# A change to a kernel

A Trainium2 kernel in raw Bass. Each change is traced through the code before it is run; then its result is given, and at the end why.

## The inputs

From the reference program:

~~~python
D_MODEL = 1024
BATCH = 1
SEQ = 256
DEPTH = 1
PLE_DIM = 256
MLA_HEADS = 8
MLA_NOPE_DIM = 64
MLA_ROPE_DIM = 32
MLA_V_DIM = 64
Q_LORA_RANK = 384
KV_LORA_RANK = 256
SB_HEADS = 8
SB_HEAD_DIM = 64
MLA_WIDTH = MLA_HEADS * MLA_V_DIM
SB_WIDTH = SB_HEADS * SB_HEAD_DIM
MIX_WIDTH = MLA_WIDTH + SB_WIDTH
IN_SPLITS = (Q_LORA_RANK,
             Q_LORA_RANK + KV_LORA_RANK,
             Q_LORA_RANK + KV_LORA_RANK + MLA_ROPE_DIM,
             Q_LORA_RANK + KV_LORA_RANK + MLA_ROPE_DIM + SB_WIDTH,
             Q_LORA_RANK + KV_LORA_RANK + MLA_ROPE_DIM + 2 * SB_WIDTH)
IN_COLS = Q_LORA_RANK + KV_LORA_RANK + MLA_ROPE_DIM + 3 * SB_WIDTH
ROPE_THETA = 10000.0
Q_BLOCK = 128
N_EXPERTS = 32
TOP_K = 4
D_FF = 1024
SWIGLU_LIMIT = 7.0
SWIGLU_ALPHA = 1.702
EXPERT_BLOCK = 128
RMS_EPS = 1e-6
MAX_POS_OFFSET = 4096
N_ATTN_HEADS = 8
HEAD_DIM = 64
D_ATTN = N_ATTN_HEADS * HEAD_DIM
MOBA_BLOCK = 256
MOBA_TOPK = 3
Q_CHUNK = 16
N_BUCKETS = 32
MAX_DISTANCE = 128
def setup_inputs(seed=0):
    out = dict(first_inputs(seed))
    for name, value in second_inputs(seed + 1).items():
        if name != "x":
            out[name + "_2"] = value
    return out
def setup_inputs(seed=0):
    import zlib
    import numpy as np
    out = dict(_drawn_inputs(seed))
    spreads = {}
    factors = {'b_gu': 8.0,
     'b_dn': 8.0,
     'g_ple': 6.768,
     'b_r_2': 23.438,
     'b_i_2': 8.0,
     'b_conv_ffn_2': 3.468}
    for name, (base, spread) in spreads.items():
        noise = np.random.default_rng([zlib.crc32(name.encode()), seed]).standard_normal(out[name].shape)
        drawn = base * np.exp(spread * noise) if base else spread * noise
        out[name] = __import__('jax').numpy.asarray(drawn.astype(out[name].dtype))
    for name, factor in factors.items():
        out[name] = (out[name] * factor).astype(out[name].dtype)
    return out
~~~

## The kernel

This version passes the check below. Parts that the changes do not touch are left out, as marked.

~~~python
import math
from contextlib import ExitStack
import numpy as np
import concourse.bass as bass
from concourse import mybir
F32 = mybir.dt.float32
F32R = mybir.dt.float32r
I32 = mybir.dt.int32
U32 = mybir.dt.uint32
ALU = mybir.AluOpType
ACT = mybir.ActivationFunctionType
AX = mybir.AxisListType
P = 128
T = 256
D = 1024
KD = D // P
# ... lines 17 to 48 left out
class Events:
    def __init__(self, sem, **groups):
        self.sem, self.base, n = sem, {}, 0
        for name, k in groups.items():
            self.base[name] = n
            n += k
    def __getitem__(self, key):
        name, i = key
        return self.sem, self.base[name] + i + 1
class Steps:
    def __init__(self, sem):
        self.sem, self.n = sem, 0
# ... lines 61 to 67 left out
        self.full, self.out = full, out
        self.uses, self.next = [0] * 8, 0
# ... lines 70 to 79 left out
    def filled(self, use):
        return self.full[use[0]], use[1] + 1
    def emptied(self, use):
        return self.out[use[0]], use[1] + 1
def build_program(nc, I, out):
    ctx = ExitStack()
    with ctx:
        def sb(name, shape, dt=F32):
            return ctx.enter_context(nc.sbuf_tensor(name, shape, dt))
        def sem(name):
            return ctx.enter_context(nc.semaphore(name))
        def bc(ap, shape):
# ... lines 92 to 97 stand in the diff
        X = sb("X", [P, 2, KD, T], F32R)
        xin = (X[:, 0], X[:, 1])
        ident = sb("ident", [P, P])
        cols = sb("cols", [P, 272])
        msk = sb("msk", [P, 3, T])
        sm = sb("sm", [P, 320])
        wr = sb("wr", [P, KD, NE])
        gp = sb("gp", [P, KD])
        posi = sb("posi", [P, 2], I32)
        ps = ctx.enter_context(nc.psum_tensor("ps", [P, 8, 512], F32))
        skew = nc.dram_tensor("skew", [8, 16, 512], F32, kind="Internal").ap()
        def ar(off, *shape):
# ... lines 110 to 113 left out
            elif len(shape) == 3:
# ... lines 115 to 120 left out
        ss, rs = sm[:, 112:116], sm[:, 116:120]
        mx, rsum, onec, epsc = sm[:, 120:136], sm[:, 136:152], sm[:, 152:153], sm[:, 155:156]
        halfc = sm[:, 158:160]
# ... lines 124 to 156 left out
        S = [x.bitcast(F32) for x in Sr]
# ... lines 158 to 188 left out
        gmix, gffn = ar(9216, 1024), ar(10240, 1024)
# ... lines 190 to 229 left out
        loads, count, held = [], [0] * len(places), {}
# ... lines 231 to 305 left out
        SPL = (L_qk + L_a + L_v + L_uq + [L_ukv] + [L_o[j] for j in (2, 3, 0, 1)] + L_pg + L2_xr + L2_qk + L2_gr + L2_v + L2_o
               + L2_up + L2_dn)
        order = {n: s for s, n in enumerate(SPL)}
        s_land = [sem(f"s_land{i}") for i in range(len(places))]
        BK = Banks([sem(f"s_full{b}") for b in range(8)], [sem(f"s_out{b}") for b in range(8)])
        full, taken = BK.full, BK.out
        s_stage = [sem(f"s_stage{i}") for i in range(4)]
        (s_x0, s_x1, s_pos, s_inv, s_brt, s_oht, s_rel, s_wr, s_skew, s_bgu, s_bdn, s_p, s_gfin, s_B, s_wbd, s_gmix,
         s_gffn, s_end0, s_end1) = (
            sem("d_" + n) for n in ("x0", "x1", "pos", "inv", "brt", "oht", "rel", "wr", "skew", "bgu", "bdn", "p", "gfin",
                                    "B", "wbd", "gmix", "gffn", "out0", "out1"))
        s_x = [s_x0, s_x1]
        s_first, s_hi0, s_lo0 = sem("s_first_half"), sem("s_first_hi"), sem("s_first_lo")
# ... lines 319 to 330 stand in the diff
        wave = Events(sem("s_wave"), sin=1, cos=1)
        s_rel0, s_over = sem("s_rel_cleared"), sem("s_over")
        s_below, logs = sem("s_stick_minus_abs"), sem("s_stick_logs")
        sticks = sem("s_stick_sums")
        weights = sem("s_stick_weights")
        s_qr, s_kh = sem("s_q_roped"), sem("s_k_heads")
# ... lines 337 to 339 left out
        hsum = Events(sem("s_h"), ple=4)
# ... lines 341 to 350 left out
        s_bhi, s_blo, s_yhi = sem("s_bias_hi"), sem("s_bias_lo"), sem("s_y_hi")
        s_lam = sem("s_lam_log")
        s_set, s_end = sem("s_set"), sem("s_end")
        o_p, o_a, o_v, o_d = (sem(f"s_o{n}") for n in "pavd")
        s_sigm, s_hple = sem("s_ple_gate"), sem("s_h_scaled")
        s_xc, s_log_a = sem("s_conv"), sem("s_log_a")
# ... lines 357 to 363 stand in the diff
        take, takes = BK.take, BK.takes
        U_c3 = take()
        U_xT = takes(4)
        U_qk = takes(2)
        U_rs = take()
        U_qk += takes(2)
# ... lines 370 to 379 left out
        BK.next = 5
# ... lines 381 to 438 left out
        BK.next = 4
# ... lines 440 to 456 left out
        U_o2 = takes(2)
        U_mix = [takes(2) for _ in range(2)]
        U_aT = takes(2)
        U_fT = [takes(2) for _ in range(2)]
        U_cv = takes(44)
        U_dd = [takes(2) for _ in range(2)]
        pair_free, n_pair = {}, 0
        ends = {6: U_a[1][1], 8: U_v[1], 10: U_uq[1][1], 11: U_ukv[1][1], 15: U_o[1][1], 17: U_pg[1][0], 19: U_pg[1][1], 29: U_v2[1], 33: U_mix[1][1]}
# ... lines 465 to 468 left out
        ends.update({34 + i: U_cv[2 * i + 1] for i in range(22)})
        for s in range(56):
            if s in ends:
                pair_free[s] = BK.filled(ends[s])
            else:
                n_pair += 1
                pair_free[s] = (s_pair, n_pair)
        pair14 = pair_free[14]
# ... lines 477 to 482 stand in the diff
            return BK.filled(U_pp[1][1]) if n == L_pp else used_at[n]
# ... lines 484 to 492 stand in the diff
        def whole(use, n=512):
            return ps[:, use[0], 0:n]
        def in_two(use):
            return ps[:, use[0], :].rearrange("p (a b) -> p a b", a=2)
        def in_four(use):
            return ps[:, use[0], :].rearrange("p (a b) -> p a b", a=4)
# ... lines 499 to 505 left out
        def _(e):
# ... lines 507 to 510 left out
            for n, (dst, src, i, before, _) in enumerate(loads):
# ... lines 512 to 528 left out
                if before:
                    pass
                elif i == 12:
# ... lines 532 to 554 left out
        def _(e):
# ... lines 556 to 618 left out
            e.dma_start(gfin, bc(I["g_final"].rearrange("(a d) -> a d", a=1), [P, D])).then_inc(s_gfin, 16)
            e.memset(ar(3072, 1024), 0.0).then_inc(pool.sem, 1)
            e.wait_ge(s_gfin, 16)
            for n in range(2):
                c = slice(n * 512, (n + 1) * 512)
                for t in range(2):
                    e.wait_ge(*hsum["ple", 2 * n + t])
                    e.tensor_tensor(u[:, t, c], h[:, t, c], gfin[:, c], ALU.mult).then_inc(s_y, 1)
                if n == 0:
                    e.wait_ge(*pool["wz", 0])
                    for i, name in enumerate(("w_r_2", "w_i_2")):
# ... lines 630 to 633 left out
            for a in range(8):
                q = slice(16 * a, 16 * a + 16)
                e.dma_start(B0[q], bass.AP(skew.tensor, 255 - 16 * a, [[511, 16], [8192, 8], [1, P]])).then_inc(s_B, 16)
                e.dma_start(B1[q], bass.AP(skew.tensor, 127 - 16 * a, [[511, 16], [8192, 8], [1, T]])).then_inc(s_B, 16)
            e.dma_start(gmix, bc(I["g_post_mix_2"], [P, D])).then_inc(s_gmix, 16)
            e.dma_start(gffn, bc(I["g_post_ffn_2"], [P, D])).then_inc(s_gffn, 16)
# ... lines 640 to 648 left out
            e.tensor_tensor(ig, ig, tv, ALU.mult).then_inc(lru.sem, 1)
        @block.scalar
        def _(e):
            own = Steps(act_own)
            primed = [300]
            def prime(f):
                e.activation(sm[:, primed[0]:primed[0] + 1], onec, f)
# ... lines 656 to 663 stand in the diff
                k = slice(4 * half, 4 * half + 4)
                e.wait_ge(*((s_first, 16) if half == 0 else (s_land[0], 16)))
                e.activation(halved(0)[0][:, k], loads[0][0][:, k], ACT.Copy).then_inc((s_hi0, s_hi)[half], 1)
            def parts(stage_, uses, hi, nk, gain, ks=None):
                for k in ks or range(0, nk, 2):
                    b = uses[k // 2][0]
                    e.wait_ge(*BK.filled(uses[k // 2]))
                    for j in range(min(2, nk - k)):
                        x = e.activation(hi[:, k + j, :], ps[:, b, j * T:(j + 1) * T], ACT.Copy, scale=gain(k + j))
                    x.then_inc(x_hi.sem, 1)
            def root(n, c, size, last, src=None, bias=epsc):
                e.wait_ge(*last)
# ... lines 676 to 687 stand in the diff
            for half in range(2):
                parts("attn", U_xT, xin[0], KD, lambda k: col("g_attn", k), (4 * half,))
                first_split(half)
                parts("attn", U_xT, xin[0], KD, lambda k: col("g_attn", k), (4 * half + 2,))
            for t in range(2):
                e.wait_ge(s_x[t], 16)
                e.activation(u[:, t, :], h[:, t, :], ACT.Square, accum_out=ss[:, t:t + 1]).then_inc(squares.sem, 1)
                if t == 0:
                    split(1)
            root(2, 0, D, squares["attn", 1])
            def q_columns(i):
                e.wait_ge(*BK.filled(U_qk[i]))
                e.activation(qsT[:, 2 * i:2 * i + 2, :], in_two(U_qk[i]), ACT.Copy).then_inc(taken[U_qk[i][0]], 1)
# ... lines 701 to 724 left out
            for t in range(2):
                e.wait_ge(*BK.filled(U_a[t][0]))
                e.activation(prow[:, t, 0:384], whole(U_a[t][0], 384), ACT.Copy,
                             scale=r0[:, t:t + 1]).then_inc(taken[U_a[t][0][0]], 1)
            split(8)
            for a, b_ in ((0, 384), (384, 640)):
                for t in range(2):
                    c = 2 * (a > 0) + t
                    e.wait_ge(*BK.emptied(U_a[t][a > 0]))
                    e.activation(u[:, t, a:b_], prow[:, t, a:b_], ACT.Square,
                                 accum_out=ss[:, c:c + 1]).then_inc(squares.sem, 1)
# ... lines 736 to 739 left out
            e.wait_ge(*squares["c", 3])
            e.activation(R8, ps[0:8, U_rb[0], :], ACT.Copy).then_inc(taken[U_rb[0]], 1)
# ... lines 742 to 744 left out
            e.wait_ge(*pair_free[8])
            e.wait_ge(s_land[loads[SPL[10]][2]], 16 * loads[SPL[10]][4])
            e.activation(halved(10)[0][:, 0], loads[SPL[10]][0][:, 0], ACT.Copy).then_inc(s_hi10, 1)
            e.activation(halved(10)[0][:, 1], loads[SPL[10]][0][:, 1], ACT.Copy).then_inc(s_hi, 1)
            split(11)
            for t in range(2):
                e.wait_ge(*BK.filled(U_v[t]))
                e.activation(vs[:, t, :], whole(U_v[t]), ACT.Copy, scale=r0[:, t:t + 1]).then_inc(taken[U_v[t][0]], 1)
            e.wait_ge(sticks, 1)
            e.activation(L[:, 0:1024], L[:, 0:1024], ACT.Exp).then_inc(weights, 1)
            for t in range(2):
                for c in range(2):
                    e.wait_ge(*BK.filled(U_uq[t][c]))
                    e.wait_ge(*normed["c", 0])
                    e.activation(qrow[:, t, c * 384:(c + 1) * 384], whole(U_uq[t][c], 384), ACT.Copy,
                                 scale=rs[:, t:t + 1]).then_inc(taken[U_uq[t][c][0]], 1)
            split(12)
            for t in range(2):
                for c in range(2):
                    e.wait_ge(s_kh, 2 * t + c + 1)
                    src = ps[:, U_ukv[t][c][0], :].rearrange("p (h d) -> p h d", h=4)
                    e.activation(vh[:, t, 4 * c:4 * c + 4, :], src[:, :, 64:128], ACT.Copy,
                                 scale=rs[:, 2 + t:3 + t]).then_inc(taken[U_ukv[t][c][0]], 1)
            for dst, uses, banks in ((qT, U_hq, (1, 3)), (kT, U_hk, range(4))):
                for i in banks:
                    e.wait_ge(*BK.filled(uses[i]))
                    e.activation(dst[0:96, 2 * i:2 * i + 2, :], in_two(uses[i])[0:96],
                                 ACT.Copy).then_inc(taken[uses[i][0]], 1)
# ... lines 773 to 775 left out
            def weights_in(g):
                x = U_wl[g]
                e.wait_ge(*BK.filled(x))
                e.activation(Z[:, g * 512:(g + 1) * 512], whole(x), ACT.Copy).then_inc(taken[x[0]], 1)
# ... lines 780 to 789 left out
            for g in (3, 5):
                e.wait_ge(*BK.filled(U_wm[g]))
                e.activation(PT[:, g * 512:(g + 1) * 512], whole(U_wm[g]), ACT.Copy).then_inc(taken[U_wm[g][0]], 1)
            for t in range(2):
                e.wait_ge(*BK.emptied(U_so[t]))
                e.activation(junk_a[:, t, :], sbh[:, t, :], ACT.Square, accum_out=ss[:, 2 + t:3 + t]).then_inc(squares.sem, 1)
            root(2, 2, 512, squares["sb", 1])
            parts("sb", U_sT, X[:, 0, 4:8], 4, lambda k: col("g_out_sb", k))
            for t in range(2):
                e.wait_ge(*BK.emptied(U_mo[t]))
                e.activation(junk_a[:, t, :], mlh[:, t, :], ACT.Square, accum_out=ss[:, t:t + 1]).then_inc(squares.sem, 1)
# ... lines 801 to 805 left out
            e.activation(bgu2, braw, ACT.Copy).then_inc(s_bhi, 1)
            e.wait_ge(*h_o(0, 1))
            e.activation(junk_m, h[:, 0, :], ACT.Square, accum_out=ss[:, 0:1]).then_inc(squares.sem, 1)
            root(1, 0, D, squares["moe", 0])
            e.wait_ge(*BK.filled(U_uT[0][0]))
            e.activation(uTp[:, 0, :], whole(U_uT[0][0]), ACT.Copy).then_inc(taken[U_uT[0][0][0]], 1)
            def rows_hi(t, c):
                e.wait_ge(s_scale, t + 1)
                e.wait_ge(*pair14)
                e.activation(uhi[:, t, c].rearrange("q (i p) -> q i p", i=4), by_rows(h[:, t, c]), ACT.Copy,
                             scale=rs[:, t:t + 1]).then_inc(s_uhi, 1)
            rows_hi(0, slice(0, 512))
            e.wait_ge(*h_o(1, 1))
            e.activation(junk_m, h[:, 1, :], ACT.Square, accum_out=ss[:, 1:2]).then_inc(squares.sem, 1)
            e.wait_ge(*BK.filled(U_uT[1][0]))
            e.activation(uTp[:, 2, :], whole(U_uT[1][0]), ACT.Copy).then_inc(taken[U_uT[1][0][0]], 1)
# ... lines 822 to 826 left out
            def gather(j, i):
# ... lines 828 to 831 left out
                for a in range(2):
                    y = e.activation(xg[j % 2][:, 2 * i + a, :], ps[:, x[0], a * 256:(a + 1) * 256], ACT.Copy,
                                     scale=gp[:, 2 * i + a:2 * i + a + 1])
                y.then_inc(taken[x[0]], 1)
            def turn(x):
# ... lines 837 to 839 left out
                e.activation(actT[x % 2], ps[:, TB, :].rearrange("p (j m) -> p j m", j=4),
                             ACT.Copy).then_inc(taken[TB], 1)
            def gates(x):
                e.wait_ge(s_glu, x + 1)
                e.activation(sig, glu, ACT.Sigmoid, scale=1.702).then_inc(s_sig, 1)
            def place(i):
# ... lines 846 to 848 left out
                e.activation(GTr[i % 2], in_two(U_pT[i]), ACT.Copy).then_inc(taken[TB], 1)
            def down(x):
# ... lines 851 to 854 left out
                e.activation(yhi[x % 2], ps[:, DB, :], ACT.Copy, scale=gs[:, x:x + 1]).then_inc(s_yhi, 1)
            def more_rounds():
                with e.If(most >= CAP + 1):
                    e.wait_ge(s_set, 1 + 2 * MORE)
                    with e.Fori(0, MORE * NE) as r:
                        e.wait_ge(o_p, r * 6 + 1)
                        for k in range(KD):
                            e.activation(xo[:, k, :], ps[:, GB, k * CAP:(k + 1) * CAP], ACT.Copy,
                                         scale=gp[:, k:k + 1]).then_inc(o_a, 1)
                        e.wait_ge(o_p, r * 6 + 2)
                        e.activation(GTo, ps[:, DB, 0:T], ACT.Copy).then_inc(o_a, 1)
                        e.wait_ge(o_v, r * 14 + 11)
                        e.activation(sig, glu, ACT.Sigmoid, scale=1.702).then_inc(o_a, 1)
                        e.wait_ge(o_p, r * 6 + 4)
                        e.activation(actT[0], ps[:, TB, :].rearrange("p (j m) -> p j m", j=4), ACT.Copy).then_inc(o_a, 1)
                        e.wait_ge(o_p, r * 6 + 5)
                        e.activation(yb[0], ps[:, DB, :], ACT.Copy).then_inc(o_a, 1)
# ... lines 872 to 877 left out
            for x in range(1, NE):
# ... lines 879 to 891 left out
                if x == 2:
# ... lines 893 to 895 left out
                    e.activation(lam0, lam0, ACT.Exp, scale=-1.0).then_inc(own.sem, own.up())
# ... lines 897 to 901 left out
                if x == EMB - 1:
                    e.wait_ge(*BK.filled(U_pp0))
                    e.activation(pT, in_two(U_pp0), ACT.Copy).then_inc(taken[TB], 1)
                if x == EMB:
                    for t in range(2):
                        for n in range(2):
                            e.wait_ge(*BK.filled(U_pp[t][n]))
                            e.activation(pp[:, t, n * 512:(n + 1) * 512], ps[:, TB, :], ACT.Copy).then_inc(taken[TB], 1)
# ... lines 910 to 913 left out
            for c in range(2):
                x = U_y[1][c]
                e.wait_ge(*BK.filled(x))
                e.activation(h[:, 1, c * 512:(c + 1) * 512], whole(x), ACT.Copy).then_inc(taken[x[0]], 1)
            parts("ple", U_hT, xin[0], KD, lambda k: col("g_ple", k))
            split(17)
            for t in range(2):
                for n in range(2):
                    e.wait_ge(*h_moe(t, n))
                e.activation(junk[:, t, :], h[:, t, :], ACT.Square, accum_out=ss[:, t:t + 1]).then_inc(squares.sem, 1)
# ... lines 924 to 926 left out
            def gate_half(n):
                for t in range(2):
                    e.wait_ge(*BK.filled(U_pg[t][n]))
                    e.activation(u[:, t, n * 512:(n + 1) * 512], whole(U_pg[t][n]), ACT.Sigmoid,
                                 scale=rs[:, t:t + 1]).then_inc(taken[U_pg[t][n][0]], 1)
            e.wait_ge(*normed["gates", 0])
# ... lines 933 to 935 left out
            e.wait_ge(*pair_free[18])
# ... lines 937 to 941 left out
            for t in range(2):
                e.wait_ge(*hsum["ple", 2 + t])
                e.activation(junk[:, t, :], h[:, t, :], ACT.Square, accum_out=ss[:, t:t + 1]).then_inc(squares.sem, 1)
            root(2, 2, D, squares["fin", 1], ss[:, 0:2])
            split(22)
            for t in range(2):
                e.wait_ge(s_y, 3 + t)
                e.activation(junk[:, t, :], u[:, t, :], ACT.Square, accum_out=ss[:, 2 + t:3 + t]).then_inc(squares.sem, 1)
            root(2, 0, D, means["fin", 0], rs[:, 0:2])
            split(23)
            e.wait_ge(*normed["fin", 0])
            for t in range(2):
                e.activation(h[:, t, :], u[:, t, :], ACT.Copy, scale=rs[:, 2 + t:3 + t]).then_inc(s_hple, 1)
            for i in range(2):
                split(24 + i)
                e.wait_ge(*BK.filled(U_q2[i]))
                e.activation(q2[:, 2 * i:2 * i + 2, :], in_two(U_q2[i]), ACT.Copy).then_inc(taken[U_q2[i][0]], 1)
# ... lines 959 to 970 left out
            e.activation(tv, rg, ACT.Tanh, scale=-1.0).then_inc(s_tanh, 1)
# ... lines 972 to 988 left out
            for t in range(2):
                e.wait_ge(*BK.filled(U_v2[t]))
                e.activation(v2[:, t, :], whole(U_v2[t]), ACT.Copy, scale=rs[:, t:t + 1]).then_inc(taken[U_v2[t][0]], 1)
# ... lines 992 to 994 left out
            for c in range(4):
                e.wait_ge(s_lru, c + 1)
                e.activation(X[:, 0, 4 + c, :], xr[:, c, :], ACT.Copy).then_inc(x_hi.sem, 1)
            split(31)
            split(32)
            for k in (0, 2):
# ... lines 1001 to 1008 stand in the diff
                    e.activation(junk[:, t, n * 512:(n + 1) * 512], whole(uses[t][n]), ACT.Square,
                                 accum_out=ss[:, 2 * t + n:2 * t + n + 1]).then_inc(squares.sem, 1)
                    if n == 0:
                        half_mean(name, t)
            def square_h(t):
# ... lines 1014 to 1030 stand in the diff
                    for j in range(4):
                        k = 4 * i + j
# ... lines 1033 to 1039 stand in the diff
                if k < 7:
                    e.wait_ge(s_xfree, k + 1)
                elif k == 7:
                    e.wait_ge(*BK.filled(U_cv[43]))
                else:
                    e.wait_ge(s_fused, k - 7)
                e.activation(X[:, 0, k % 8, :], fT[:, k, :], ACT.Copy).then_inc(s_fhi, 1)
            for i in range(11):
                for half in range(2):
                    for m in range(2):
                        x = U_cv[4 * i + 2 * half + m]
# ... lines 1051 to 1060 left out
                        e.activation(tmp[y], ps[:, x[0], 0:T], ACT.Identity, scale=col("w_conv_ffn_2b", c),
                                     bias=col("b_conv_ffn_2", c)).then_inc(s_conv, 1)
                for m in range(2):
                    y = 4 * (i % 2) + m
                    e.wait_ge(*BK.emptied(U_cv[4 * i + 2 + m]))
                    e.activation(tmp[y + 2], tmp[y + 2], ACT.Gelu_apprx_tanh).then_inc(s_ggelu, 1)
            for k in range(22):
                if k + 6 < 22:
                    inner(k + 6)
                if k % 2 and 58 + k // 2 < len(SPL):
                    split(58 + k // 2)
            prime(ACT.Sqrt)
            for t in range(2):
                square_rows("end", t, U_dd)
                root_rows("end", t)
        @block.vector
        def _(e):
# ... lines 1078 to 1080 left out
            def split(s):
                hi, lo = halved(s)
                e.wait_ge(s_hi, s + 1)
                e.tensor_tensor(lo, loads[SPL[s]][0], hi.bitcast(F32), ALU.subtract).then_inc(s_lo, 1)
            def first_split(half):
                hi, lo = halved(0)
                k = slice(4 * half, 4 * half + 4)
                e.wait_ge((s_hi0, s_hi)[half], 1)
                e.tensor_tensor(lo[:, k], loads[0][0][:, k], hi[:, k].bitcast(F32),
                                ALU.subtract).then_inc((s_lo0, s_lo)[half], 1)
            def parts(stage_, uses, hi, lo, nk, gain, ks=None):
                for k in ks or range(0, nk, 2):
                    b = uses[k // 2][0]
                    e.wait_ge(*x_hi[stage_, k // 2])
# ... lines 1095 to 1098 left out
            def over_root(name, i, c, n):
                e.wait_ge(*roots[name, i])
                step(e.reciprocal(rs[:, c:c + n], rs[:, c:c + n]))
                e.wait_ge(*own.now())
            def columns_in(tile, use, event):
                e.wait_ge(*BK.filled(use))
                n = used[tile]
                e.tensor_copy(cols[:, col0[tile]:col0[tile] + n], whole(use, n)).then_inc(taken[use[0]], 1)
# ... lines 1107 to 1120 left out
            x.then_inc(normed.sem, 1)
# ... lines 1122 to 1145 left out
            e.tensor_copy(rsb1, whole(U_rs, T)).then_inc(taken[U_rs[0]], 1)
# ... lines 1147 to 1155 left out
            def rope(x1, x2, c, s_, tmp1, tmp2, last=None):
# ... lines 1157 to 1166 left out
                else:
                    x.then_inc(last, 1)
            for tile in range(3):
                e.wait_ge(*BK.filled(U_c[tile]))
                n = used[tile]
                e.tensor_copy(cols[:, col0[tile]:col0[tile] + n], whole(U_c[tile], n)).then_inc(taken[U_c[tile][0]], 1)
# ... lines 1173 to 1232 left out
            hi, lo = halved(10)
# ... lines 1234 to 1394 left out
            def gates(x):
# ... lines 1396 to 1499 left out
            for c in range(2):
                x = U_y[0][c]
                e.wait_ge(*BK.filled(x))
                e.tensor_copy(h[:, 0, c * 512:(c + 1) * 512], whole(x)).then_inc(taken[x[0]], 1)
# ... lines 1504 to 1507 left out
            e.wait_ge(*roots["ple", 0])
            e.reciprocal(rs[:, 0:2], rs[:, 0:2]).then_inc(normed.sem, 1)
# ... lines 1510 to 1524 left out
            e.wait_ge(*roots["fin", 0])
# ... lines 1526 to 1530 left out
            e.wait_ge(*squares["fin", 3])
            e.tensor_tensor(r2, r2, ss[:, 2:4], ALU.mult).then_inc(means.sem, 1)
            e.wait_ge(*roots["fin", 1])
# ... lines 1534 to 1539 left out
            e.tensor_scalar(dg[:, 1, :], ident[:, :], rs[:, 1:2], None, ALU.mult).then_inc(normed.sem, 1)
# ... lines 1541 to 1546 left out
            e.tensor_copy(rsb, whole(U_rsb, T)).then_inc(taken[U_rsb[0]], 1)
            e.wait_ge(*BK.emptied(U_rsb))
            for m in range(2):
                e.wait_ge(*BK.filled(U_xr[m]))
                e.tensor_tensor(xr[:, m, :], whole(U_xr[m], T), rsb, ALU.mult).then_inc(taken[U_xr[m][0]], 1)
# ... lines 1552 to 1619 left out
            for g, x in enumerate(U_w2):
                e.wait_ge(*BK.filled(x))
                e.tensor_copy(PT3[:, g * 512:(g + 1) * 512], whole(x)).then_inc(taken[x[0]], 1)
            e.wait_ge(exps2, 16)
            step(e.reciprocal(rsum, rsum))
# ... lines 1625 to 1629 left out
            for c in range(4):
                e.wait_ge(*x_hi["lru", c])
                e.tensor_tensor(X[:, 1, 4 + c, :], xr[:, c, :], X[:, 0, 4 + c, :].bitcast(F32),
                                ALU.subtract).then_inc(s_lrul, 1)
            e.wait_ge(*sums2_done)
            for t in range(2):
                rv = rsum[:, 8 * t:8 * t + 8].rearrange("p (s i) -> p i s", s=2)
                e.wait_ge(*BK.filled(U_o2[t]))
                e.tensor_tensor(o2[:, t, :].rearrange("p (i s d) -> p i s d", i=4, s=2),
                                ps[:, U_o2[t][0], :].rearrange("p (i s d) -> p i s d", i=4, s=2),
                                bc(rv.unsqueeze(3), [P, 4, 2, 64]), ALU.mult).then_inc(taken[U_o2[t][0]], 1)
            split(31)
            split(32)
            for k in (0, 2):
                x = U_aT[k // 2]
                e.wait_ge(*x_hi["aT", k // 2])
# ... lines 1646 to 1654 stand in the diff
                    gained(name, t, n, uses, gb)
            def add_rows(t, n, uses):
                x = uses[t][n]
                c = slice(n * 512, (n + 1) * 512)
                e.scalar_tensor_tensor(out=h[:, t, c], in0=u[:, t, c], scalar=rs[:, t:t + 1], in1=h[:, t, c], op0=ALU.mult,
# ... lines 1660 to 1682 stand in the diff
                    for j in range(4):
                        k = 4 * i + j
                        c = slice(t * P, (t + 1) * P)
                        y = e.scalar_tensor_tensor(out=X[:, 1, k, c], in0=ps[:, x[0], j * P:(j + 1) * P],
# ... lines 1687 to 1692 stand in the diff
                e.tensor_tensor(X[:, 1, k % 8, :], fT[:, k, :], X[:, 0, k % 8, :].bitcast(F32),
                                ALU.subtract).then_inc(s_flo, 1)
            for i in range(11):
                for half in range(2):
                    for m in range(2):
                        n = 4 * i + 2 * half + m
                        x = U_cv[n]
# ... lines 1700 to 1712 left out
                for m in range(2):
                    y = 4 * (i % 2) + m
                    e.wait_ge(*BK.emptied(U_cv[4 * i + m]))
                    e.wait_ge(s_ggelu, 2 * i + m + 1)
                    e.tensor_tensor(fT[:, 2 * i + m, :], tmp[y], tmp[y + 2], ALU.mult).then_inc(s_f, 1)
            for k in range(22):
                if k + 6 < 22:
                    inner(k + 6)
                if k % 2 and 58 + k // 2 < len(SPL):
                    split(58 + k // 2)
# ... lines 1723 to 1729 stand in the diff
        def _(e):
            def claim(use):
                if use[1]:
                    e.wait_ge(*BK.out_before(use))
            def mm3(o, x, w, start, stop, wide):
                pairs = ((x[0], w[0]), (x[0], w[1]), (x[1], w[0])) if wide else ((w[0], x[0]), (w[0], x[1]), (w[1], x[0]))
                for i, (l, r) in enumerate(pairs):
                    y = e.matmul(o, l, r, start=start and i == 0, stop=stop and i == 2)
                return y
# ... lines 1739 to 1746 left out
            def rows_in(s, ks, kk0, uses, x, k_first, k_last, width, n_cols, x_ready=None, by_tile=False, w_ready=None):
                hi, lo = halved(s)
                e.wait_ge(*(w_ready or lo_done(s)))
                ns = range(len(uses[0]))
                turns = [(i, k, t, (n,)) for t in range(2) for n in ns for i, k in enumerate(ks)] if by_tile else [
                    (i, k, t, ns) for i, k in enumerate(ks) for t in range(2)]
                for i, k, t, ns in turns:
                    if x_ready and t == 0:
                        e.wait_ge(*x_ready(k))
                    for n in ns:
                        use = uses[t][n]
                        c = slice(n * width, min((n + 1) * width, n_cols))
                        if k == k_first:
                            claim(use)
                        y = mm3(ps[:, use[0], 0:c.stop - c.start], [z[:, k, t * P:(t + 1) * P] for z in x],
                                (hi[:, kk0 + i, c], lo[:, kk0 + i, c]), k == k_first, k == k_last, True)
                        if k == k_last:
                            y.then_inc(full[use[0]], 1)
                return y
            def rows_part(s, ks, t, n, uses, x_ready, last):
                hi, lo = halved(s)
                e.wait_ge(*lo_done(s))
                use, c = uses[t][n], slice(n * 512, (n + 1) * 512)
# ... lines 1770 to 1776 left out
            def rows_first(s, ks, uses, x_hi_ready, x_ready, part_free):
                hi, lo = halved(s)
                e.wait_ge(s_hi, s + 1)
                for part, (z, w) in enumerate(((xin[0], hi), (xin[0], lo), (xin[1], hi))):
                    if part == 1:
                        e.wait_ge(*lo_done(s))
# ... lines 1783 to 1793 left out
            def columns_first(s, uses, ks, x_hi_ready, x_ready):
                hi, lo = halved(s)
                if 0 in ks:
                    e.wait_ge(s_hi, s + 1)
                for part, (w, z) in enumerate(((hi, xin[0]), (lo, xin[0]), (hi, xin[1]))):
                    if part == 1 and 0 in ks:
                        e.wait_ge(*lo_done(s))
                    for m in range(2):
                        c = slice(m * P, (m + 1) * P)
                        if part == 0 and 0 in ks:
                            claim(uses[m])
                        for k in ks:
                            if part == 0 and m == 0:
                                for token in x_hi_ready(k):
                                    e.wait_ge(*token)
                            if part == 2 and m == 0:
                                for token in x_ready(k):
                                    e.wait_ge(*token)
                            y = e.matmul(whole(uses[m], T), w[:, k, c], z[:, k, :], start=part == 0 and k == 0,
                                         stop=part == 2 and k == KD - 1)
                        if part == 2 and k == KD - 1:
                            y.then_inc(full[uses[m][0]], 1)
            def columns_in(s, m, ap, ks=range(KD), x_ready=None):
                hi, lo = halved(s)
# ... lines 1818 to 1824 left out
            def two_columns(s, use):
                e.wait_ge(*lo_done(s))
# ... lines 1827 to 1843 left out
            e.transpose(whole(U_c3, 8), stage[0:8, 3, :], ident[0:8, 0:8]).then_inc(full[U_c3[0]], 1)
# ... lines 1845 to 1848 left out
            hi, lo = halved(0)
            for m in range(2):
                c = slice(m * P, (m + 1) * P)
                for k in range(KD):
                    if m == 0 and k % 4 == 0:
                        e.wait_ge(*((s_lo0, 1) if k == 0 else lo_done(0)))
# ... lines 1855 to 1861 left out
            e.wait_ge(*normed["attn", 0])
# ... lines 1863 to 1867 left out
            for tile in range(3):
# ... lines 1869 to 1871 left out
                e.transpose(whole(U_c[tile], n), stage[0:n, tile, :], ident[0:n, 0:n]).then_inc(full[U_c[tile][0]], 1)
# ... lines 1873 to 1892 left out
            def a_rows(s, k, t, c):
                hi, lo = halved(s)
# ... lines 1895 to 1903 left out
            e.wait_ge(*lo_done(4))
# ... lines 1905 to 2132 left out
            def down(x):
                claim(U_dn[x])
                e.wait_ge(*BK.emptied(U_turn[x]))
                for kk in range(KD):
                    n, i, m = L_dn[x][kk]
                    w = slot(n, (m, D))[:, i]
                    if i == 0:
                        e.wait_ge(s_land[loads[n][2]], 16 * loads[n][4])
# ... lines 2141 to 2210 left out
            for x in range(1, NE):
# ... lines 2212 to 2247 left out
                if x == EMB:
                    w = slot(L_pp, (2, D))
                    e.wait_ge(*BK.emptied(U_pp0))
                    e.wait_ge(s_land[loads[L_pp][2]], 16 * loads[L_pp][4])
# ... lines 2252 to 2270 left out
            rows_in(18, range(0, 4), 0, pg1, xin, 0, 7, 512, 512).then_inc(s_pair, 1)
            e.wait_ge(*hsum["ple", 1])
# ... lines 2273 to 2276 left out
            e.wait_ge(*lo_done(20))
# ... lines 2278 to 2280 left out
            e.wait_ge(*hsum["ple", 3])
            for i in (2, 3):
                turned(U_yT[i], h, 2 * i, 2)
            columns_first(20, U_xr[0:2], range(4, 8), lambda k: [x_hi["fin2", k // 2 - 2]], yT_ready)
# ... lines 2285 to 2287 left out
            e.wait_ge(*normed["fin", 0])
# ... lines 2289 to 2307 left out
            rows_in(28, range(0, 4), 0, one_bank(U_v2), xin, 0, 7, 512, 512).then_inc(s_pair, 1)
            rows_in(29, range(4, 8), 0, one_bank(U_v2), xin, 0, 7, 512, 512)
# ... lines 2310 to 2312 left out
            weigh_values(PT3, v2, U_o2, U_w2)
            mix_ready = lambda k: BK.emptied(U_aT[k // 2]) if k < 4 else (s_lrul, k - 3)
            rows_in(30, (4, 5), 0, U_mix, xin, 4, 3, 512, 1024, mix_ready).then_inc(s_pair, 1)
            for i in range(2):
                claim(U_aT[i])
                for j in range(2):
                    for t in range(2):
                        e.wait_ge(*BK.emptied(U_o2[t]))
                        k = 2 * i + j
                        y = e.transpose(ps[:, U_aT[i][0], j * T + t * P:j * T + (t + 1) * P], o2[:, t, k * P:(k + 1) * P],
# ... lines 2323 to 2346 stand in the diff
                    x = U_cv[2 * i + m]
                    claim(x)
                    if i == 21 and m:
                        for k in range(7):
                            columns_in(34 + i, m, whole(x, T), (k,)).then_inc(s_xfree, 1)
                        columns_in(34 + i, m, whole(x, T), (7,)).then_inc(full[x[0]], 1)
                        continue
                    columns_in(34 + i, m, whole(x, T)).then_inc(full[x[0]], 1)
            turns = [(k, t, (0, 1)) for k in range(20) for t in range(2)] + [
                (k, t, (n,)) for t in range(2) for n in range(2) for k in (20, 21)]
            for k, t, ns in turns:
                s = 56 + k // 2
                hi, lo = halved(s)
                if t == 0:
                    e.wait_ge(*lo_done(s))
                    e.wait_ge(s_flo, k + 1)
                for n in ns:
                    x = U_dd[t][n]
                    c = slice(n * 512, (n + 1) * 512)
                    if k == 0:
                        claim(x)
                    y = mm3(whole(x), [z[:, k % 8, t * P:(t + 1) * P] for z in xin], (hi[:, k % 2, c], lo[:, k % 2, c]),
# ... lines 2369 to 2393 left out
~~~

## The check

Each version is built for the chip and then run in the instruction-level simulator with its race detector on. The run must end, and the outputs must be finite and agree with the reference within bounds. A version can fail by a data race, a semaphore race, a deadlock, NaN or inf, wrong values, a read of memory that it has not written, or a refusal by the build. The simulator fills memory that was never written with NaN and refuses most reads of bytes that still belong to an earlier tile.

## Change 1, to the kernel above

~~~diff
--- before.py
+++ after.py
@@ -92,6 +92,8 @@
             return ap.broadcast_to(shape)
         ring = sb("ring", [P, NSLOT, SLOTW])
         h = sb("h", [P, 2, D])
+        with nc.sbuf_tensor("arena_r", [P, 20480], F32R) as arena_r:
+            pass
         arena = sb("arena", [P, 20480])
         u = arena[:, 18432:20480].rearrange("p (t d) -> p t d", t=2)
         W = sb("W", [P, 2, 2, SLOTW], F32R)
@@ -319,12 +321,12 @@
         s_scat = sem("s_scattered")
         act_own, dve_own = sem("s_act_own"), sem("s_dve_own")
         pool = Events(sem("s_pool"), zero=1, ident=1, mzero=2, msk=3, iota=1, one=1, tri=2, i32=1, ez=1, eoh=2, wz=1)
-        squares = Events(sem("s_squares"), attn=2, c=4, sb=2, mla=2, moe=2, ple=2, fin=4, mix=4, ffn=2, end=4)
+        squares = Events(sem("s_squares"), attn=2, c=4, sb=2, mla=2, moe=2, ple=2, fin=4, mix0=2, ffn0=1, mix1=2, ffn1=1, end0=2, end1=2)
         means = Events(sem("s_means"), fin=1)
-        s_half = Events(sem("s_half_means"), mix=2, end=2)
-        roots = Events(sem("s_roots"), attn=1, c=2, sb=1, mla=1, moe=2, ple=1, fin=2, mix=2, ffn=2, end=2)
+        s_half = Events(sem("s_half_means"), mix0=1, mix1=1, end0=1, end1=1)
+        roots = Events(sem("s_roots"), attn=1, c=2, sb=1, mla=1, moe=2, ple=1, fin=2, mix0=1, ffn0=1, mix1=1, ffn1=1, end0=1, end1=1)
         s_kT = sem("s_k_scaled")
-        normed = Events(sem("s_normed"), attn=1, c=1, sb=1, mla=1, gates=1, fin=1, ffn=1)
+        normed = Events(sem("s_normed"), attn=1, c=1, sb=1, mla=1, gates=1, fin=1, ffn=2)
         x_hi = Events(sem("s_x_hi"), attn=4, c=3, sb=2, mla=2, ple=4, fin=2, fin2=2, lru=4, aT=2, ffn=4)
         s_hi, s_lo, s_pair = sem("s_w_hi"), sem("s_w_lo"), sem("s_w_pair")
         angle = Events(sem("s_angle"), sin=1, cos=1)
@@ -357,7 +359,7 @@
         s_ri, s_decay, s_tanh, s_root2, s_gelu = (sem("s_" + n) for n in ("r_i", "decay", "tanh", "root", "gelu"))
         s_var = sem("s_one_minus")
         lru = Events(sem("s_lru_pool"), ix=1, av2=1, it=1)
-        s_xfree, s_r0, s_u0 = sem("s_x_free"), sem("s_ffn_root0"), sem("s_ffn_rows0")
+        s_xfree = sem("s_x_free")
         s_lru, s_lrul = sem("s_lru"), sem("s_lru_lo")
         s_o2 = sem("s_o2")
         s_conv, s_ggelu, s_f, s_fhi, s_flo, s_fused = (sem("s_" + n) for n in ("ffn_id", "ffn_gelu", "ffn", "f_hi", "f_lo", "f_used"))
@@ -477,6 +479,8 @@
         pair_free[14] = BK.filled(U_gath[NE // 4 - 1, 3])
         pair_free[15] = BK.filled(U_y[1][1])
         pair_free.update({56 + j: (s_fused, 2 * j + 2) for j in range(11)})
+        def pair_before(s):
+            return pair_free[{35: 32, 36: 33}.get(s, s - 2)]
         def unloaded(n):
             if n in order:
                 return lo_done(order[n])
@@ -484,9 +488,11 @@
         def lo_done(s):
             return s_lo, s + 1
         def halved(s):
-            n, b = SPL[s], s % 2
+            n, b = SPL[s], (s if s < 34 else s - 1) % 2
             w = loads[n][0]
             m = w.shape[1]
+            if s == 34:
+                return [arena_r[:, 11264 + 2048 * j:13312 + 2048 * j].rearrange("p (a b) -> p a b", a=m) for j in range(2)]
             return [W[:, b, j, 0:m * w.shape[2]].rearrange("p (a b) -> p a b", a=m) for j in range(2)]
         def pairs_of(x, a):
             return x.rearrange("p (r i) k -> p r i k", r=2)[:, :, 2 * a:2 * a + 2, :]
@@ -656,8 +662,11 @@
                 primed[0] += 1
             def split(s):
                 n = SPL[s]
-                if s >= 2:
-                    e.wait_ge(*pair_free[s - 2])
+                if s == 34:
+                    e.wait_ge(s_lrul, 4)
+                    e.wait_ge(*BK.filled(U_o2[1]))
+                elif s >= 2:
+                    e.wait_ge(*pair_before(s))
                 e.wait_ge(s_land[loads[n][2]], 16 * loads[n][4])
                 e.activation(halved(s)[0], loads[n][0], ACT.Copy).then_inc(s_hi, 1)
             def first_split(half):
@@ -676,12 +685,12 @@
                 e.activation(rs[:, c:c + n], ss[:, c:c + n] if src is None else src, ACT.Sqrt, scale=1.0 / size,
                              bias=bias).then_inc(roots.sem, 1)
             def half_mean(name, t):
-                e.wait_ge(*squares[name, 2 * t])
+                e.wait_ge(*squares[f"{name}{t}", 0])
                 e.activation(halfc[:, t:t + 1], ss[:, 2 * t:2 * t + 1], ACT.Identity, scale=1.0 / D,
                              bias=epsc).then_inc(s_half.sem, 1)
             def root_rows(name, t):
-                e.wait_ge(*s_half[name, t])
-                root(1, t, D, squares[name, 2 * t + 1], ss[:, 2 * t + 1:2 * t + 2], halfc[:, t:t + 1])
+                e.wait_ge(*s_half[f"{name}{t}", 0])
+                root(1, t, D, squares[f"{name}{t}", 1], ss[:, 2 * t + 1:2 * t + 2], halfc[:, t:t + 1])
             e.wait_ge(*pool["one", 0])
             prime(ACT.Sqrt)
             e.wait_ge(*BK.emptied(U_c3))
@@ -1001,8 +1010,8 @@
                 e.wait_ge(*BK.filled(U_aT[k // 2]))
                 e.activation(X[:, 0, k:k + 2, :], in_two(U_aT[k // 2]), ACT.Copy).then_inc(x_hi.sem, 1)
             split(33)
+            split(34)
             prime(ACT.Sqrt)
-            split(34)
             def square_rows(name, t, uses):
                 for n in range(2):
                     e.wait_ge(*BK.filled(uses[t][n]))
@@ -1014,17 +1023,7 @@
                 for n in range(2):
                     e.wait_ge(*BK.emptied(U_mix[t][n]))
                 e.activation(u[:, t, :], h[:, t, :], ACT.Square, accum_out=ss[:, t:t + 1]).then_inc(squares.sem, 1)
-            square_rows("mix", 0, U_mix)
-            root_rows("mix", 0)
-            square_rows("mix", 1, U_mix)
-            root_rows("mix", 1)
-            square_h(0)
-            root(1, 2, D, squares["ffn", 0], ss[:, 0:1])
-            e.wait_ge(s_r0, 1)
-            e.activation(u[:, 0, :], h[:, 0, :], ACT.Copy, scale=rs[:, 2:3]).then_inc(s_u0, 1)
-            square_h(1)
-            root(1, 3, D, squares["ffn", 1], ss[:, 1:2])
-            for t in range(2):
+            def x_hi_rows(t):
                 for i in range(2):
                     x = U_fT[t][i]
                     e.wait_ge(*BK.filled(x))
@@ -1033,7 +1032,17 @@
                         y = e.activation(X[:, 0, k, t * P:(t + 1) * P], ps[:, x[0], j * P:(j + 1) * P], ACT.Copy,
                                          scale=col("g_pre_ffn_2", k))
                     y.then_inc(x_hi.sem, 1)
+            square_rows("mix", 0, U_mix)
+            root_rows("mix", 0)
+            square_h(0)
+            root(1, 2, D, squares["ffn0", 0], ss[:, 0:1])
+            square_rows("mix", 1, U_mix)
+            root_rows("mix", 1)
+            x_hi_rows(0)
+            square_h(1)
+            root(1, 3, D, squares["ffn1", 0], ss[:, 1:2])
             split(35)
+            x_hi_rows(1)
             prime(ACT.Gelu_apprx_tanh)
             def inner(k):
                 e.wait_ge(s_f, k + 1)
@@ -1646,9 +1655,10 @@
                 e.tensor_tensor(X[:, 1, k:k + 2, :], in_two(x), X[:, 0, k:k + 2, :].bitcast(F32),
                                 ALU.subtract).then_inc(taken[x[0]], 1)
             split(33)
+            split(34)
             def gained(name, t, n, uses, gb):
                 c = slice(n * 512, (n + 1) * 512)
-                e.wait_ge(*squares[name, 2 * t + n])
+                e.wait_ge(*BK.filled(uses[t][n]))
                 step(e.tensor_tensor(u[:, t, c], whole(uses[t][n]), gb[:, c], ALU.mult))
             def gained_rows(name, t, uses, gb):
                 for n in range(2):
@@ -1660,23 +1670,7 @@
                                        op1=ALU.add).then_inc(taken[x[0]], 1)
             e.wait_ge(s_hple, 2)
             e.wait_ge(s_gmix, 16)
-            gained_rows("mix", 0, U_mix, gmix)
-            over_root("mix", 0, 0, 1)
-            for n in range(2):
-                add_rows(0, n, U_mix)
-            gained_rows("mix", 1, U_mix, gmix)
-            over_root("mix", 1, 1, 1)
-            add_rows(1, 0, U_mix)
-            e.wait_ge(*roots["ffn", 0])
-            e.reciprocal(rs[:, 2:3], rs[:, 2:3]).then_inc(s_r0, 1)
-            add_rows(1, 1, U_mix)
-            hi, lo = halved(34)
-            e.wait_ge(s_hi, 35)
-            e.tensor_tensor(lo[:, 0:4], loads[SPL[34]][0][:, 0:4], hi[:, 0:4].bitcast(F32), ALU.subtract)
-            over_root("ffn", 1, 3, 1)
-            e.tensor_scalar(u[:, 1, :], h[:, 1, :], rs[:, 3:4], None, ALU.mult).then_inc(normed.sem, 1)
-            e.tensor_tensor(lo[:, 4:8], loads[SPL[34]][0][:, 4:8], hi[:, 4:8].bitcast(F32), ALU.subtract).then_inc(s_lo, 1)
-            for t in range(2):
+            def x_lo_rows(t):
                 for i in range(2):
                     x = U_fT[t][i]
                     e.wait_ge(*x_hi["ffn", 2 * t + i])
@@ -1687,6 +1681,22 @@
                                                    scalar=col("g_pre_ffn_2", k), in1=X[:, 0, k, c].bitcast(F32), op0=ALU.mult,
                                                    op1=ALU.subtract)
                     y.then_inc(taken[x[0]], 1)
+            def normed_rows(t):
+                over_root(f"ffn{t}", 0, 2 + t, 1)
+                e.tensor_scalar(u[:, t, :], h[:, t, :], rs[:, 2 + t:3 + t], None, ALU.mult).then_inc(normed.sem, 1)
+            gained_rows("mix", 0, U_mix, gmix)
+            over_root("mix0", 0, 0, 1)
+            for n in range(2):
+                add_rows(0, n, U_mix)
+            gained("mix", 1, 0, U_mix, gmix)
+            normed_rows(0)
+            gained("mix", 1, 1, U_mix, gmix)
+            over_root("mix1", 0, 1, 1)
+            for n in range(2):
+                add_rows(1, n, U_mix)
+            x_lo_rows(0)
+            normed_rows(1)
+            x_lo_rows(1)
             split(35)
             def inner(k):
                 e.wait_ge(s_fhi, k + 1)
@@ -1723,7 +1733,7 @@
             e.wait_ge(s_gffn, 16)
             for t in range(2):
                 gained_rows("end", t, U_dd, gffn)
-                over_root("end", t, t, 1)
+                over_root(f"end{t}", 0, t, 1)
                 for n in range(2):
                     add_rows(t, n, U_dd)
         @block.tensor
@@ -2323,24 +2333,67 @@
                                         ident[:, :])
                 y.then_inc(full[U_aT[i][0]], 1)
             rows_in(31, (6, 7), 0, U_mix, xin, 4, 3, 512, 1024, mix_ready).then_inc(s_pair, 1)
-            rows_in(32, (0, 1), 0, U_mix, xin, 4, 3, 512, 1024, mix_ready).then_inc(s_pair, 1)
-            rows_in(33, (2, 3), 0, U_mix, xin, 4, 3, 512, 1024, mix_ready, by_tile=True)
-            for t in range(2):
-                if t == 0:
-                    e.wait_ge(s_u0, 1)
-                else:
-                    e.wait_ge(*normed["ffn", 0])
+            def tile_rows(s, ks, t, last):
+                hi, lo = halved(s)
+                e.wait_ge(*lo_done(s))
+                for n in range(2):
+                    use, c = U_mix[t][n], slice(n * 512, (n + 1) * 512)
+                    for i, k in enumerate(ks):
+                        e.wait_ge(*mix_ready(k))
+                        y = mm3(whole(use), [z[:, k, t * P:(t + 1) * P] for z in xin], (hi[:, i, c], lo[:, i, c]), False,
+                                last and k == ks[-1], True)
+                    if last:
+                        y.then_inc(full[use[0]], 1)
+                return y
+            tile_rows(32, (0, 1), 0, False)
+            tile_rows(33, (2, 3), 0, True)
+            tile_rows(32, (0, 1), 1, False).then_inc(s_pair, 1)
+            tile_rows(33, (2, 3), 1, True)
+            def turned_tile(t):
+                e.wait_ge(*normed["ffn", t])
                 for i in range(2):
                     x = U_fT[t][i]
                     claim(x)
                     for j in range(4):
                         y = e.transpose(ps[:, x[0], j * P:(j + 1) * P], u[:, t, (4 * i + j) * P:(4 * i + j + 1) * P], ident[:, :])
                     y.then_inc(full[x[0]], 1)
-            fT_ready = lambda k: [BK.emptied(U_fT[t][k // 4]) for t in range(2)]
-            fT_hi_ready = lambda k: [x_hi["ffn", 2 + k // 4]]
-            for i in range(22):
-                if i == 0:
-                    columns_first(34, U_cv[0:2], range(KD), fT_hi_ready, fT_ready)
+            def tile_columns(s, t, uses):
+                hi, lo = halved(s)
+                e.wait_ge(s_hi, s + 1)
+                q = slice(t * P, (t + 1) * P)
+                for part, (w, z) in enumerate(((hi, xin[0]), (lo, xin[0]), (hi, xin[1]))):
+                    if part == 1:
+                        e.wait_ge(*lo_done(s))
+                    for m in range(2):
+                        c = slice(m * P, (m + 1) * P)
+                        if part == 0 and t == 0:
+                            claim(uses[m])
+                        for k in range(KD):
+                            if part == 0 and m == 0:
+                                e.wait_ge(*x_hi["ffn", 2 * t + k // 4])
+                            if part == 2 and m == 0:
+                                e.wait_ge(*BK.emptied(U_fT[t][k // 4]))
+                            y = e.matmul(ps[:, uses[m][0], q], w[:, k, c], z[:, k, q], start=part == 0 and k == 0,
+                                         stop=part == 2 and k == KD - 1)
+                        if part == 2 and t:
+                            y.then_inc(full[uses[m][0]], 1)
+            for t in range(2):
+                turned_tile(t)
+                tile_columns(34, t, U_cv[0:2])
+            for i in range(1, 22):
+                if i == 1:
+                    hi, lo = halved(35)
+                    e.wait_ge(s_hi, 36)
+                    for m in range(2):
+                        x, c = U_cv[2 + m], slice(m * P, (m + 1) * P)
+                        claim(x)
+                        for part, (w, z) in enumerate(((hi, xin[0]), (hi, xin[1]), (lo, xin[0]))):
+                            if part == 2 and m == 0:
+                                e.wait_ge(*lo_done(35))
+                            for k in range(KD):
+                                y = e.matmul(whole(x, T), w[:, k, c], z[:, k, :], start=part == 0 and k == 0,
+                                             stop=part == 2 and k == KD - 1)
+                        y.then_inc(full[x[0]], 1)
                     continue
                 e.wait_ge(*lo_done(34 + i))
                 for m in range(2):
~~~

### Trace

1. The hunks in order.
 - `arena_r`: an F32R tensor of 20480 words per partition, opened and closed just before `arena` of the same size.
 - Events: `squares`, `s_half` and `roots` renamed per tile; `normed` ffn becomes 2.
 - `s_r0` and `s_u0` go.
 - `pair_before`; `halved(34)` moves to arena words 11264 to 15360; the parity of W shifts by one for s>34.
 - ACT `split(34)` waits `s_lrul` 4 and `U_o2[1]` filled, and comes before the prime.
 - ACT ffn order is changed; `x_hi_rows(t)` is split out.
 - DVE `split(34)` follows `split(33)`; `gained` waits `BK.filled` instead of `squares`.
 - DVE order: `normed_rows`, `x_lo_rows`; names for "end".
 - PE: `tile_rows`, `turned_tile`, `tile_columns`, and a special case for weight 35.

2. Event counts. Old `mix=4, ffn=2, end=4` is 10 squares. New is 2+1+2+1+2+2 = 10. ACT issues mix0 (2), ffn0 (1), mix1 (2), ffn1 (1), end0 (2), end1 (2), which is the declared order. Roots go mix0, ffn0, mix1, ffn1, end0, end1, again as declared. `s_half` goes mix0, mix1, end0, end1. The numbering agrees.

3. W buffers. s=33 uses 33%2=1, s=35 uses 34%2=0, s=36 uses 35%2=1, s=37 uses 0. `split(35)` overwrites the buffer of 32 and waits `pair_free[32]`, an `s_pair` count. That increment is on `tile_rows(32, (0, 1), 1, False)`, the last use of 32. `split(36)` waits `pair_free[33]` = `U_mix[1][1]` filled, set by the last `tile_rows(33, ..., 1, True)`. For 37 the rule gives `pair_free[35]` = `U_cv[3]` filled, the last matmul of weight 35. Each overwrite has its reader behind it.

4. Weight 34 in the arena. Words 11264 to 13312 hold hi and 13312 to 15360 hold lo; `gffn` ends at 11264 and `u` starts at 18432, so neither is touched. The other tenants of that range are in left-out lines. The waits cover the last read of `PT3` and `v2` by `weigh_values` and the `xr` reads counted by `s_lrul`; nothing printed contradicts the choice. Writer and reader both use `arena_r`: ACT writes hi, DVE waits `s_hi` 35 and writes lo, PE waits `s_hi` and `lo_done(34)` = 35.

5. Does the chain of engines deadlock? ACT `square_h(0)` waits for `U_mix[0]` emptied, by DVE `add_rows(0, n)`, which needs roots mix0, already issued by ACT. ACT then squares mix1; PE fills it after tile 0 with only weight waits. DVE `normed_rows(0)` needs ffn0, issued before mix1 on ACT. PE `turned_tile(0)` needs normed 0; ACT `x_hi_rows(0)` needs that. DVE `x_lo_rows(0)` comes after `add_rows(1, n)`, whose root mix1 precedes `x_hi_rows(0)` on ACT. `square_h(1)` needs `add_rows(1, ...)`; ffn1 releases `normed_rows(1)`; `turned_tile(1)` follows. `split(35)` on ACT needs only the tile work already done. No cycle appears.

6. Overwrites of X. `x_hi_rows(0)` writes all eight k of `X[:, 0]`, columns 0 to 127, while mix matmuls read the same cells. It waits `U_fT[0][i]` filled, and those transposes follow every `tile_rows` on PE; the Trainium skill's TensorE page says matmuls complete in program order. DVE writes to `X[:, 1]` follow `x_hi`. Closed.

7. PSUM accumulation in `tile_columns`. Tile 0 starts with part 0, k 0 into columns 0:128 of bank `U_cv[m]`, and ends at part 2, k 7. Tile 1's `start` clears the whole bank's bits after that, and only writes columns 128:256. Data of tile 0 stays, no later matmul adds to it. The two groups are never open together. Weight 35 runs 24 matmuls per bank with one start; its X reads follow tile 1's waits, and all of X is ready by then.

8. Small cells. `square_h(0)` overwrites `ss[:, 0:1]` after `half_mean` read it, ordered by the `s_half` wait. `square_h(1)` overwrites `ss[:, 1:2]`, read by root mix0, which DVE waited for before releasing `U_mix[0]`. `normed_rows(0)` writes `u[:, 0]` after ffn0's root, itself after the square that used `u[:, 0]` as its output. Ordered.

9. Now `gained`. Removed: `e.wait_ge(*squares[name, 2 * t + n])`. Added: `e.wait_ge(*BK.filled(uses[t][n]))`. The instruction that follows on DVE is `e.tensor_tensor(u[:, t, c], whole(uses[t][n]), gb[:, c], ALU.mult)`, reading 512 fp32 of the bank on all 128 partitions. ACT's `square_rows` has `e.wait_ge(*BK.filled(uses[t][n]))` and then reads `whole(uses[t][n])` with Square. Question: what now orders these two reads of one bank?

10. First trip, mix, t=0, n=0. PE raises `full` of bank `U_mix[0][0]`. ACT waits for that value and reads; DVE waits for the same value and reads. DVE's other waits, `s_hple` 2 and `s_gmix` 16, are earlier events. DVE's first wait on an ACT result of this tile is `over_root("mix0", ...)`, after both `gained` calls. ACT does not wait for DVE until `square_h(0)`. So the reads are unordered. For t=1, n=0, `gained("mix", 1, 0, ...)` comes before `normed_rows(0)`, again with only `filled`. For end, t=0 and t=1, the same code runs on `U_dd`.

11. Is a read against a read harmless? The Trainium skill's PSUM page says it is not: two different engines on one bank and the same 32-partition quadrants at once raise a collision, ScalarE read with VectorE read included, and the readers mostly get wrong data. Both accesses cover all four quadrants. Elsewhere the code keeps two readers apart: ACT waits `s_kh` before reading `U_ukv`, after DVE. The deleted wait did that job here; its data was not otherwise needed by the multiply.

12. Bank release stays sound: `add_rows` raises `taken` only after `over_root`, which stands behind both squares. That protects the next write, not the concurrent reads.

13. Weighing. Counts, buffers, accumulation and progress close; the arena's left-out tenants are a lesser doubt. The simultaneous ACT and DVE read of `U_mix[0][0]` is unordered and is met first, then recurs in every tile. The forecast is a PSUM bank conflict reported by the race detector; the remaining chance is that the detector accepts two reads.

Verdict before the run: it fails with a data race (chance of passing: 24 in 100).

### Result

The version failed with a data race.

~~~text
PsumBankConflict: PSUM bank conflict (core 0): Activation READ(ps) and the earlier DVE READ(ps) both use PSUM bank 6, partitions 0-31, and nothing orders them: the earlier instruction is DVE instruction #525 and engine Activation is only synchronized with DVE instructions through #523.
Prior Instruction I-3428 : DVE TensorTensor wait:S[s_full6]>=64 out=[dt.float32@arena_set+18432:[[20480, 128], [1, 512]]] in=[dt.float32@ps_set+3072:[[4096, 128], [1, 512]], dt.float32@arena_set+9216:[[20480, 128], [1, 512]]] op=AluOpType.mult  update:S[s_dve_own]++1
Current Instruction I-1795 : ACT Activation wait:S[s_full6]>=64 out=[dt.float32@arena_set+15360:[[20480, 128], [1, 512]], dt.float32@sm_set+112:[[320, 128], [1, 1]]] in=[dt.float32@ps_set+3072:[[4096, 128], [1, 512]], 0, 1, 0] func=ActivationFunctionType.Square  update:S[s_squares]++1
~~~

## Trying a fix

Steps 9 to 11 found this fault. Output `arena_set+18432` with `gmix` at 9216 is `gained` for mix, t=0, n=0, DVE #525; ACT's Square reads the same bank 6. Both wait only `s_full6` 64. ACT knows DVE through #523. `gained` must wait for the Square again.

~~~diff
--- before.py
+++ after.py
@@ -1659,5 +1659,5 @@
             def gained(name, t, n, uses, gb):
                 c = slice(n * 512, (n + 1) * 512)
-                e.wait_ge(*BK.filled(uses[t][n]))
+                e.wait_ge(*squares[f"{name}{t}", n])
                 step(e.tensor_tensor(u[:, t, c], whole(uses[t][n]), gb[:, c], ALU.mult))
             def gained_rows(name, t, uses, gb):
~~~

Each Square completes before the multiply on its bank, for mix and end, both tiles. The counts follow ACT's order, and `mix1` needs only `add_rows(0, n)`, which precedes it on DVE, so no cycle arises. PE's fill stays implied through ACT. The remaining risk is a fault hidden behind this one: the left-out tenants of arena words 11264 to 15360, or the two groups in one bank in `tile_columns`. That leaves passing likelier than not. Chance of passing: 73 in 100.

The patched version passed the check.

The run confirms that this patch passes the check; the patched version was not run on a chip. It cures the fault through one wait in `gained`, for mix and end alike. It gives up that the multiply may start at the bank's `full` event, and keeps the rest of the change. "`mix1` needs only `add_rows(0, n)`" holds for DVE's part: its Square also waits for `BK.filled(uses[t][n])` from PE.

## Why change 1 failed

The rule is that of the Trainium skill's PSUM page: two engines must not access one bank in the same 32-partition quadrant at once, two reads included. Before the change, the `squares` wait in `gained` put each multiply behind the Square of its bank.

The fault can show on a chip too: by that page overlapping reads raise `PSUM_COLLISION` (status 1004) and mostly return wrong data.

The trace in hindsight. Steps 9 to 11 decided it, and they hold.

Step 5 is false in "with only weight waits": `tile_rows` also runs `e.wait_ge(*mix_ready(k))`, for k 0 to 3, already met by tile 0, so its conclusion of no cycle holds. Its claim that `split(35)` needs only tile work is also too narrow: `split` waits on `s_land` for its load as well. The patched version ended, so this made no cycle.

Step 4 left the arena's other tenants to unprinted lines, and step 11's DVE read of `U_ukv` is unprinted as well. The patched version passed with weight 34 still in the arena, which settles the first doubt for the simulator only. The failing run's message settles step 13's doubt whether the detector accepts two reads. No second fault showed.

To carry over. When a wait on another engine's result is removed or replaced, here by a wait for the producer's `full` event, check whether it also kept two engines from accessing one PSUM bank and quadrant at once, two reads included, even if its data is not needed.
